# A change to a kernel

A Trainium2 kernel in Tile for eight cores. Each change is traced through the code before it is run; then its result is given, and at the end why.

## The inputs

From the reference program:

~~~python
D_MODEL = 1024
BATCH = 1
SEQ = 2048
DEPTH = 1
MIX_WIDTH = D_MODEL
HGRN_WIDTH = MIX_WIDTH // 2
HGRN_HEADS = 4
HGRN_HEAD_DIM = HGRN_WIDTH // HGRN_HEADS
GLA_VAL = MIX_WIDTH - HGRN_WIDTH
GLA_HEADS = 4
GLA_KEY = GLA_VAL // 2
GLA_DK = GLA_KEY // GLA_HEADS
GLA_DV = GLA_VAL // GLA_HEADS
GLA_RANK = 16
GLA_GATE_NORM = 16.0
IN_SIZES = (HGRN_WIDTH, HGRN_WIDTH, HGRN_WIDTH, HGRN_WIDTH,
            GLA_KEY, GLA_KEY, GLA_VAL, GLA_VAL, GLA_RANK)
IN_DIM = sum(IN_SIZES)
CHUNK = 64
D_FF = 2816
CONV_W = 3
N_MOD = 6
EPS = 1e-6
kernel_name = "hybrid_hgrn2_gla_convffn_adaln"
_first_inputs = setup_float32
_narrow_inputs = setup_float32
_drawn_inputs = setup_float32
def setup_float32(seed: int = 0) -> dict:
    key = jax.random.key(0)
    ks = jax.random.split(key, 20)
    f32 = jnp.float32
    nrm = lambda k, shape, s: jax.random.normal(k, shape, f32) * s
    L, D = DEPTH, D_MODEL
    return {
        "x": nrm(ks[0], (BATCH, SEQ, D), 1.0),
        "c": nrm(ks[1], (BATCH, D), 1.0),
        "ln1_g": 1.0 + nrm(ks[2], (L, D), 0.02),
        "ln2_g": 1.0 + nrm(ks[3], (L, D), 0.02),
        "w_ada": nrm(ks[4], (L, D, N_MOD * D), 0.5 * D ** -0.5),
        "b_ada": nrm(ks[5], (L, N_MOD * D), 0.01),
        "w_in": nrm(ks[6], (L, D, IN_DIM), D ** -0.5),
        "lb_params": nrm(ks[7], (L, HGRN_WIDTH), 0.1),
        "w_gk": nrm(ks[8], (L, GLA_RANK, GLA_KEY), GLA_RANK ** -0.5),
        "b_gk": nrm(ks[9], (L, GLA_KEY), 0.01),
        "gn_a": 1.0 + nrm(ks[10], (L, HGRN_HEAD_DIM), 0.02),
        "gn_b": 1.0 + nrm(ks[11], (L, GLA_DV), 0.02),
        "w_out": nrm(ks[12], (L, MIX_WIDTH, D), MIX_WIDTH ** -0.5),
        "w_up": nrm(ks[13], (L, D, 2 * D_FF), D ** -0.5),
        "conv_w": nrm(ks[14], (L, CONV_W, 2 * D_FF), CONV_W ** -0.5),
        "conv_b": nrm(ks[15], (L, 2 * D_FF), 0.01),
        "w_down": nrm(ks[16], (L, D_FF, D), D_FF ** -0.5),
        "lnf_g": 1.0 + nrm(ks[17], (D,), 0.02),
    }
def setup_float32(seed=0):
    import zlib
    import numpy as np
    out = dict(_first_inputs(seed))
    spreads = {}
    factors = {}
    for name, (base, spread) in spreads.items():
        noise = np.random.default_rng([zlib.crc32(name.encode()), seed]).standard_normal(out[name].shape)
        drawn = base * np.exp(spread * noise) if base else spread * noise
        out[name] = __import__('jax').numpy.asarray(drawn.astype(out[name].dtype))
    for name, factor in factors.items():
        out[name] = (out[name] * factor).astype(out[name].dtype)
    return out
def setup_float32(seed=0):
    out = dict(_narrow_inputs(seed))
    wider = {'ln1_g': 7.15,
     'ln2_g': 11.0,
     'b_ada': 5.18,
     'b_gk': 12.0,
     'gn_a': 12.0,
     'gn_b': 12.0,
     'conv_b': 12.0,
     'lnf_g': 3.23}
    for name, times in wider.items():
        mean = out[name].mean()
        out[name] = (mean + times * (out[name] - mean)).astype(out[name].dtype)
    return out
def setup_float32(seed=0):
    import zlib
    import numpy as np
    out = dict(_drawn_inputs(seed))
    spreads = {}
    factors = {'b_gk': 6.178}
    for name, (base, spread) in spreads.items():
        noise = np.random.default_rng([zlib.crc32(name.encode()), seed]).standard_normal(out[name].shape)
        drawn = base * np.exp(spread * noise) if base else spread * noise
        out[name] = __import__('jax').numpy.asarray(drawn.astype(out[name].dtype))
    for name, factor in factors.items():
        out[name] = (out[name] * factor).astype(out[name].dtype)
    return out
def setup_inputs():
    return {k: jnp.asarray(v).astype(jnp.bfloat16) for k, v in setup_float32(0).items()}
~~~

## The kernel

This version passes the check below.

~~~python
import contextlib
import math
import ml_dtypes
import numpy as np
import concourse.bass as bass
from concourse import mybir
BF = mybir.dt.bfloat16
F32 = mybir.dt.float32
U8 = mybir.dt.uint8
A = mybir.ActivationFunctionType
OP = mybir.AluOpType
RG = [list(range(8))]
EPS = 1e-6
CLAMP = 40.0
NOSYNC = mybir.DependencyInfo(mybir.DependencyClass.NoSync, mybir.DependencyReason.DATA)
SYNC = mybir.DependencyInfo(mybir.DependencyClass.Sync, mybir.DependencyReason.DATA)
def input_shard_spec():
    return {}
def _tables():
    per = np.zeros((8, 128, 8), np.float32)
    shift = np.zeros((8, 128, 128), np.float32)
    for c in range(8):
        hg = c < 4
        s = 1.0 if hg else 1.0 / 16.0
        per[c, :, 0] = 1.0 if hg else 0.0
        per[c, :, 1] = -1.0 if hg else -s
        if not hg:
            per[c, 64:, 1] = s
            per[c, :64, 2] = math.log(1.0 / 8.0)
            for i in range(64):
                shift[c, 64 + i, i] = 1.0
        per[c, :, 3] = -s
        per[c, :, 4] = 0.0 if c == 0 else 1.0
        per[c, :, 5] = 0.0 if hg else 1.0
        per[c, :, 6] = CLAMP
        per[c, :, 7] = EPS
    s_idx = np.arange(128)[:, None]
    c_idx = np.arange(128)[None, :]
    causal = ((s_idx % 64) <= c_idx[:, :64]).astype(np.uint8)
    causal = np.tile(causal, (1, 4))
    ident = np.eye(128, dtype=np.float32)
    return per, shift.astype(ml_dtypes.bfloat16), causal, ident.astype(ml_dtypes.bfloat16)
def kernel(tc, ins, outs):
    nc = tc.nc
    V, S, G, T = nc.vector, nc.scalar, nc.gpsimd, nc.tensor
    per_np, shift_np, causal_np, ident_np = _tables()
    per_d = nc.inline_tensor(per_np, name="per_core_table")
    shift_d = nc.inline_tensor(shift_np, name="shift_table")
    causal_d = nc.inline_tensor(causal_np, name="causal_table")
    ident_d = nc.inline_tensor(ident_np, name="ident_table")
    pid = nc.partition_id()
    x = ins["x"][0]
    w_in = ins["w_in"][0]
    w_out = ins["w_out"][0]
    w_up = ins["w_up"][0]
    w_down = ins["w_down"][0]
    out = outs[0][0]
    NWU = 6
    def dep(inst, on, info=SYNC):
        tc.add_manual_dep(inst.ins, on.ins.name, info, reason="order")
    def gather(dst, src, pat="R p f -> S p R f", stream=None):
        with tc.collective(replica_groups=RG, shared_outs=[dst], sems=1, stream=stream) as cc:
            (r,) = cc.sems
            inc = cc.remote_dma_broadcast_einops(dst, src, remote_sem=r, repeat=pat)
            trigger = cc.last_trigger
            cc.wait_inc(r, inc, acquire=[dst])
        return trigger
    def v3(t):
        return t[:].rearrange("p (n i) -> p n i", i=64)
    stk = contextlib.ExitStack()
    stk.enter_context(tc.block(name="main", schedule_with_timeline_sim=True))
    kp = stk.enter_context(tc.sbuf_pool(name="keep", bufs=1, side="left"))
    pp = stk.enter_context(tc.psum_pool(name="ps", bufs=1))
    def bank(tag, shape, dt=F32):
        return pp.tile(shape, dt, tag=tag, name="ps_" + tag, bufs={"pj": 3, "tA": 2}.get(tag, 1))
    ident = kp.tile([128, 128], BF, name="ident")
    per = kp.tile([128, 8], F32, name="per")
    ones_h = kp.tile([128, 128], BF, name="ones_h")
    ones_d = kp.tile([128, 128], BF, name="ones_d")
    ones_c = kp.tile([128, 1], BF, name="ones_c")
    vecA = kp.tile([128, 18], F32, name="vecA")
    gnv = kp.tile([128, 2], F32, name="gnv")
    vecT = kp.tile([128, 64], F32, name="vecT")
    cwT = kp.tile([128, 3, 44], F32, name="cwT")
    mod1 = kp.tile([128, 16], F32, name="mod1")
    mod2 = kp.tile([128, 32], F32, name="mod2")
    s2 = kp.tile([128, 8], F32, name="s2")
    gn = kp.tile([128, 1], F32, name="gn")
    gt = kp.tile([128, 1], F32, name="gtmp")
    wo = kp.tile([128, 8, 1024], BF, name="wo")
    xres = kp.tile([128, 8, 2, 130], BF, name="xres")
    x1T = kp.tile([128, 8, 2, 130], F32, name="x1T")
    h2T = kp.tile([128, 8, 2, 130], BF, name="h2T")
    oT = [kp.tile([128, 8, 130], BF, name="oT%d" % P) for P in range(2)]
    act = kp.tile([128, 22, 256], BF, name="act")
    m_h, sgn, lnq, negs, halo, m_g, c40, epsc = (per[:, i : i + 1] for i in range(8))
    sh1, sc1 = mod1[:, 0:8], mod1[:, 8:16]
    gt1, sh2, sc2, gt2 = (mod2[:, 8 * i : 8 * i + 8] for i in range(4))
    gna, gnb = gnv[:, 0:1], gnv[:, 1:2]
    ln2_g, lnf_g, b2, conv_b = vecT[:, 0:8], vecT[:, 8:16], vecT[:, 16:20], vecT[:, 20:64]
    att = contextlib.ExitStack()
    ap = att.enter_context(tc.sbuf_pool(name="att", bufs=1, side="left"))
    st = contextlib.ExitStack()
    sp_ = st.enter_context(tc.sbuf_pool(name="start", bufs=1, side="right"))
    vrowA = sp_.tile([18, 128], BF, name="vrowA")
    gnrow = sp_.tile([2, 128], BF, name="gnrow")
    vrow = sp_.tile([64, 128], BF, name="vrow")
    cwrow = sp_.tile([44, 3, 128], BF, name="cwrow")
    xo = sp_.tile([128, 2, 1024], BF, name="xo")
    wada1 = sp_.tile([128, 8, 256], BF, name="wada1")
    wada2 = sp_.tile([128, 8, 512], BF, name="wada2")
    wraw = sp_.tile([128, 8, 4, 128], BF, name="wraw")
    wr = sp_.tile([128, 8, 16], BF, name="wr")
    wgk = sp_.tile([16, 64], BF, name="wgk")
    bgk = sp_.tile([1, 64], BF, name="bgk")
    xr = sp_.tile([128, 2, 1024], BF, name="xr")
    xh = sp_.tile([4, 1024], BF, name="xh")
    shiftm = ap.tile([128, 128], BF, name="shiftm")
    causal = ap.tile([128, 4, 64], U8, name="causal")
    xv = x.rearrange("(p r i) d -> r p i d", p=4, r=8)
    wav = ins["w_ada"][0].rearrange("(k p) c -> p k c", p=128)
    wv = w_in.rearrange("(k p) c -> p k c", p=128)
    isg = pid // 4
    hh = pid % 4
    off1 = isg * 2048 + hh * 64 + (pid % (4 - isg * 3)) * 64
    def row(v):
        return v.rearrange("(r p) -> r p", p=128)
    def load_xo(a):
        for q in range(2):
            nc.sync.dma_start(out=xo[64 * q : 64 * q + 64, a, :], in_=xv[bass.ds(pid, 1), 2 * a + q, :, :])
    S.preload_act_table_set("natural_log_exp_and_others")
    nc.sync.dma_start(out=vrowA[0:8, :], in_=row(ins["c"][0]))
    S.dma_start(out=ident[:], in_=ident_d[:, :])
    load_xo(0)
    nc.sync.dma_start(out=wada1[:], in_=wav[:, :, bass.ds(pid * 256, 256)])
    S.dma_start(out=vrowA[8:16, :], in_=row(ins["ln1_g"][0]))
    S.dma_start(out=vrowA[16:18, :], in_=row(ins["b_ada"][0][bass.ds(pid * 256, 256)]))
    G.dma_start(out=per[:], in_=per_d[bass.ds(pid, 1), :, :])
    nc.sync.dma_start(out=wraw[:, :, 1, :], in_=wv[:, :, bass.ds(pid * 128 + 512, 128)])
    G.dma_start(out=wr[:], in_=wv[:, :, 3584:3600])
    G.dma_start(out=wgk[:], in_=ins["w_gk"][0][:, bass.ds(hh * 64, 64)])
    G.dma_start(out=bgk[:], in_=ins["b_gk"][0:1, bass.ds(hh * 64, 64)])
    nc.sync.dma_start(out=gnrow[0:1, :], in_=ins["gn_a"][0:1, :])
    nc.sync.dma_start(out=gnrow[1:2, :], in_=ins["gn_b"][0:1, :])
    V.memset(ones_h[:], 1.0 / 128.0)
    V.memset(ones_d[:], 1.0 / 1024.0)
    V.memset(ones_c[:], 1.0 / 1024.0)
    ones_r = ap.tile([1, 128], BF, name="ones_r")
    V.memset(ones_r[:], 1.0)
    xnT = [sp_.tile([128, 2, 8, 64], BF, name="xnT%d" % a) for a in range(2)]
    ss = sp_.tile([128, 2], F32, name="ss")
    rs = sp_.tile([128, 2], F32, name="rs")
    junk = sp_.tile([128, 1024], BF, name="junk")
    xn = sp_.tile([128, 2, 1024], BF, name="xn")
    marks = {}
    def own_x(a):
        sq = S.activation(junk[:], xo[:, a, :], A.Square, accum_out=ss[:, a : a + 1])
        if a:
            dep(sq, marks["wrT"], NOSYNC)
        S.activation(rs[:, a : a + 1], ss[:, a : a + 1], A.Ln, scale=1.0 / 1024.0, bias=epsc)
        marks["rs", a] = S.activation(rs[:, a : a + 1], rs[:, a : a + 1], A.Exp, scale=-0.5)
        marks["xn", a] = V.tensor_scalar(xn[:, a, :], xo[:, a, :], rs[:, a : a + 1], None, OP.mult)
        pt = bank("tA", [128, 8, 128], BF)
        for k in range(8):
            T.transpose(pt[:, k, :], xn[:, a, 128 * k : 128 * k + 128], ident[:])
        for q in range(2):
            marks["xnT", a] = V.tensor_copy(xnT[a][:, q, :, :], pt[:, :, 64 * q : 64 * q + 64])
    own_x(0)
    pv_ = bank("pj", [128, 18], BF)
    T.transpose(pv_[:], vrowA[:], ident[0:18, 0:18])
    V.tensor_copy(vecA[:], pv_[:])
    ce = sp_.tile([128, 8], F32, name="ce")
    cond = sp_.tile([128, 8], BF, name="cond")
    V.tensor_scalar(ce[:], vecA[:, 0:8], -80.0, None, OP.max)
    S.activation(ce[:], ce[:], A.Exp, scale=-1.0)
    V.tensor_scalar(ce[:], ce[:], 1.0, None, OP.add)
    V.reciprocal(ce[:], ce[:])
    V.tensor_tensor(cond[:], vecA[:, 0:8], ce[:], OP.mult)
    def ada(dst, wa, n, bias, tag):
        pada = bank(tag, [128, n])
        for j in range(n):
            for k in range(8):
                T.matmul(
                    pada[:, j : j + 1], wa[:, k, 128 * j : 128 * j + 128], cond[:, k : k + 1],
                    start=(k == 0), stop=(k == 7),
                )
        V.tensor_tensor(dst[:], pada[:], bias, OP.add)
    modp1 = sp_.tile([128, 2], F32, name="modp1")
    ada(modp1, wada1, 2, vecA[:, 16:18], "o")
    mod1_sent = gather(mod1[:].rearrange("p (r j) -> p r j", r=8), modp1[:], stream="mod")
    hT = {}
    def xgather(p):
        hT[p] = ap.tile([128, 8, 8, 64], BF, tag="hT", name="hT", bufs=2)
        return gather(hT[p][:], xnT[p // 2][:, p % 2, :, :], "R p k i -> S p k R i")
    dep(xgather(0), mod1_sent, NOSYNC)
    xgather(1)
    late = []
    for a in range(1, 2):
        load_xo(a)
    late.append(nc.sync.dma_start(out=wraw[:, :, 3, :], in_=wv[:, :, bass.ds(pid * 128 + (isg * 1024 + 1536), 128)]))
    late.append(nc.sync.dma_start(out=wraw[:, :, 2, :], in_=wv[:, :, bass.ds(pid * 128 + (isg * 1024 + 1024), 128)]))
    late.append(nc.sync.dma_start(out=wraw[:, :, 0, 0:64], in_=wv[:, :, bass.ds(off1, 64)]))
    late.append(nc.sync.dma_start(out=wraw[:, :, 0, 64:128], in_=wv[:, :, bass.ds(off1 + (isg * 192 + 64), 64)]))
    G.dma_start(out=shiftm[:], in_=shift_d[bass.ds(pid, 1), :, :])
    G.dma_start(out=causal[:].rearrange("p a b -> p (a b)"), in_=causal_d[:, :])
    for d in late:
        dep(d, marks["xnT", 0])
    scanm = ap.tile([128, 8, 65], F32, name="scanm")
    G.memset(scanm[:], 1.0)
    G.memset(scanm[:, :, 0:1], 0.0)
    sps = [ap.tile([128, 8, 65], F32, name="sp%d" % i) for i in range(2)]
    scs = [ap.tile([128, 4, 128], BF, name="sc%d" % i) for i in range(2)]
    qzs = [ap.tile([128, 8, 64], BF, name="qz%d" % i) for i in range(2)]
    for t in sps + scs + qzs:
        G.memset(t[:], 0.0)
    s1 = sp_.tile([128, 8], F32, name="s1")
    ns1 = sp_.tile([128, 8], F32, name="ns1")
    sh1b = sp_.tile([128, 8], BF, name="sh1b")
    prt = bank("tA", [16, 8, 128], BF)
    for k in range(8):
        T.transpose(prt[:, k, :], wr[:, k, :], ident[:])
    wrT = sp_.tile([16, 8, 128], BF, name="wrT")
    marks["wrT"] = S.copy(wrT[:, 0:4, :], prt[:, 0:4, :])
    V.tensor_copy(wrT[:, 4:8, :], prt[:, 4:8, :])
    wgkm = sp_.tile([16, 2, 64], BF, name="wgkm")
    bgk2 = sp_.tile([1, 2, 64], BF, name="bgk2")
    for i in range(2):
        G.tensor_scalar(wgkm[:, i, :], wgk[:], per[0:16, 5:6], None, OP.mult)
        G.tensor_copy(bgk2[:, i, :], bgk[:])
    mgb = sp_.tile([1, 1], BF, name="mgb")
    G.tensor_copy(mgb[:], per[0:1, 5:6])
    ws = ap.tile([128, 8, 4, 128], BF, name="ws")
    warm = bank("pj", [128, 512])
    for k in range(8):
        T.matmul(warm[:], ones_d[:], junk[:, 0:512], start=(k == 0), stop=(k == 7))
    wf = sp_.tile([128, 8, 128], BF, name="wf")
    for h in range(2):
        pe = bank("uE" if h == 0 else "uO", [128, 4, 128])
        for k in range(4):
            T.matmul(pe[:, k, :], wrT[:, 4 * h + k, :], wgkm[:].rearrange("p a b -> p (a b)"), start=True, stop=True)
        V.scalar_tensor_tensor(
            wf[:, 4 * h : 4 * h + 4, :], wraw[:, 4 * h : 4 * h + 4, 1, :], m_h, pe[:], OP.mult, OP.add
        )
    V.scalar_tensor_tensor(s1[:], sc1, 1.0, vecA[:, 8:16], OP.add, OP.mult)
    V.tensor_scalar(ns1[:], s1[:], -1.0, None, OP.mult)
    V.tensor_copy(sh1b[:], sh1)
    for k in range(8):
        if k % 3 == 1:
            S.activation(ws[:, k, 1, :], wf[:, k, :], A.Identity, scale=ns1[:, k : k + 1])
        else:
            V.tensor_scalar(ws[:, k, 1, :], wf[:, k, :], ns1[:, k : k + 1], None, OP.mult)
    bias = ap.tile([128, 4], F32, name="bias")
    bz, bz40, bg, bq = (bias[:, i : i + 1] for i in range(4))
    def shift_bias(j, src):
        pb = bank("o", [128, 1])
        for k in range(8):
            T.matmul(pb[:], src[:, k, :], sh1b[:, k : k + 1], start=(k == 0), stop=(k == 7 and j > 0))
        if j == 0:
            T.matmul(pb[:], bgk2[:].rearrange("p a b -> p (a b)"), mgb[:], start=False, stop=True)
            V.tensor_scalar(bz, pb[:], -1.0, None, OP.mult)
            V.tensor_scalar(bz40, pb[:], CLAMP, None, OP.add)
        else:
            V.tensor_copy(bias[:, j + 1 : j + 2], pb[:])
    shift_bias(0, wf[:])
    pv_ = bank("tA", [128, 2], BF)
    T.transpose(pv_[:], gnrow[:], ident[0:2, 0:2])
    V.tensor_copy(gnv[:], pv_[:])
    V.tensor_scalar(gt[:], gna, m_h, None, OP.mult)
    V.scalar_tensor_tensor(gn[:], gnb, m_g, gt[:], OP.mult, OP.add)
    def fold(k, blk):
        if k % 2:
            V.tensor_scalar(ws[:, k, blk, :], wraw[:, k, blk, :], s1[:, k : k + 1], None, OP.mult)
        else:
            S.activation(ws[:, k, blk, :], wraw[:, k, blk, :], A.Identity, scale=s1[:, k : k + 1])
    for k in range(8):
        fold(k, 3)
    shift_bias(1, wraw[:, :, 3, :])
    for k in range(8):
        fold(k, 2)
    pbv = bank("tA", [1, 128])
    for k in range(8):
        T.matmul(pbv[:], sh1b[:, k : k + 1], wraw[:, k, 2, :], start=(k == 0), stop=(k == 7))
    bvr = ap.tile([1, 128], BF, name="bvr")
    V.tensor_copy(bvr[:], pbv[:])
    for k in range(8):
        fold(k, 0)
    shift_bias(2, wraw[:, :, 0, :])
    own_x(1)
    Q = ap.tile([128, 8, 128], F32, name="Qst")
    prevT = ap.tile([128, 1], F32, name="prevT")
    V.memset(Q[:], 0.0)
    V.memset(prevT[:], 0.0)
    stage = [ap.tile([128, 8, 130], BF, name="stage%d" % P) for P in range(2)]
    G.memset(stage[0][:, 0, 0:2], 0.0)
    def piece(p):
        P = p // 2
        src = hT[p][:].rearrange("p k r i -> p k (r i)")
        sb = lambda n, dt=F32, bufs=2: ap.tile([128, 512], dt, tag=n, name=n, bufs=bufs)
        def proj(blk):
            ps = bank("pj", [128, 512])
            for k in range(8):
                mm = T.matmul(ps[:], ws[:, k, blk, :], src[:, k, :], start=(k == 0), stop=(k == 7))
            marks[p, blk] = mm
            return ps
        psz = proj(1)
        e = sb("e", bufs=1)
        S.activation(e[:], psz[:], A.Relu, scale=-1.0, bias=bz40)
        zb = sb("zb")
        V.tensor_scalar(zb[:], psz[:], bz, None, OP.add)
        S.activation(e[:], e[:], A.Exp, scale=-1.0, bias=c40)
        S.activation(e[:], e[:], A.Ln, bias=1.0)
        sp = sps[p % 2]
        V.tensor_tensor(sp[:, :, 1:65], v3(zb), v3(e), OP.max)
        cs = ap.tile([128, 8, 65], F32, tag="cs", name="cs", bufs=1)
        V.tensor_tensor_scan(
            cs[:].rearrange("p n i -> p (n i)"), scanm[:].rearrange("p n i -> p (n i)"),
            sp[:].rearrange("p n i -> p (n i)"), 0.0, OP.mult, OP.add,
        )
        d1 = ap.tile([128, 8, 65], F32, tag="d1", name="d1", bufs=2)
        V.tensor_tensor(d1[:], cs[:], cs[:, :, 33:34].to_broadcast([128, 8, 65]), OP.subtract)
        E1 = sb("E1", BF)
        S.activation(v3(E1), d1[:, :, 1:65], A.Exp, scale=sgn, bias=lnq)
        dk = sb("dk", bufs=1)
        G.tensor_tensor(v3(dk), v3(zb), d1[:, :, 0:64], OP.add)
        Ek = sb("Ek", BF)
        S.activation(Ek[:], dk[:], A.Exp, scale=m_h)
        cc = ap.tile([128, 8], F32, tag="cc", name="cc", bufs=2)
        V.tensor_tensor(cc[:, 1:8], cs[:, 1:8, 33], d1[:, 0:7, 64], OP.add)
        V.tensor_tensor(cc[:, 0:1], cs[:, 0, 33:34], prevT[:], OP.add)
        V.tensor_copy(prevT[:], d1[:, 7, 64:65])
        S.activation(cc[:], cc[:], A.Exp, scale=negs)
        psg = proj(3)
        gp = sb("gp")
        V.tensor_scalar(gp[:], psg[:], bg, -CLAMP, OP.add, OP.max)
        sg = sb("sg", bufs=1)
        S.activation(sg[:], gp[:], A.Exp, scale=-1.0)
        S.activation(sg[:], sg[:], A.Ln, bias=1.0)
        S.activation(sg[:], sg[:], A.Exp, scale=-1.0)
        sgb = sb("sgb", BF)
        G.tensor_tensor(sgb[:], gp[:], sg[:], OP.mult)
        psv = bank("pj", [128, 4, 128])
        for t in range(4):
            for k in range(8):
                T.matmul(psv[:, t, :], src[:, k, 128 * t : 128 * t + 128], ws[:, k, 2, :], start=(k == 0), stop=False)
            T.matmul(psv[:, t, :], ones_r[:], bvr[:], start=False, stop=True)
        vt = ap.tile([128, 4, 128], BF, tag="vt", name="vt", bufs=2)
        S.copy(vt[:], psv[:])
        psq = proj(0)
        qk = sb("qk", BF)
        V.scalar_tensor_tensor(qk[:], psq[:], bq, E1[:], OP.add, OP.mult)
        pss = bank("tA", [128, 512])
        T.matmul(pss[:], shiftm[:], qk[:], start=True, stop=True)
        kk = sb("kk", BF)
        V.scalar_tensor_tensor(kk[:], Ek[:], m_h, pss[:], OP.mult, OP.add)
        pkt = bank("tA", [128, 4, 128], BF)
        for j in range(4):
            T.transpose(pkt[:, j, :], kk[:, 128 * j : 128 * j + 128], ident[:])
        kT = ap.tile([128, 4, 128], BF, tag="kT", name="kT", bufs=2)
        S.copy(kT[:], pkt[:])
        qz = qzs[p % 2]
        G.tensor_copy(qz[:, :, 32:64], v3(qk)[:, :, 32:64])
        psu = [bank("uE", [128, 4, 128]), bank("uO", [128, 4, 128])]
        for n in range(8):
            b = 64 * (n % 2)
            T.matmul(psu[n % 2][:, n // 2, :], kT[b : b + 64, n // 2, :], vt[b : b + 64, n // 2, :], start=True, stop=True)
        R = ap.tile([128, 8, 128], BF, tag="R", name="R", bufs=2)
        for n in range(8):
            if n % 2:
                S.activation(R[:, n, :], Q[:, n, :], A.Identity, scale=cc[:, n : n + 1])
            else:
                G.tensor_scalar(R[:, n, :], Q[:, n, :], cc[:, n : n + 1], None, OP.mult)
            V.scalar_tensor_tensor(
                Q[:, (n + 1) % 8, :], Q[:, n, :], cc[:, n : n + 1], psu[n % 2][:, n // 2, :], OP.mult, OP.add
            )
        psc = bank("tA", [128, 4, 64])
        for j in range(4):
            for t in range(4):
                n = 2 * j + t // 2
                rhs = qz[:, n, :] if t % 2 else qk[:, 64 * n : 64 * n + 64]
                T.matmul(psc[32 * t : 32 * t + 32, j, :], kk[:, 128 * j + 32 * t : 128 * j + 32 * t + 32], rhs, start=True, stop=True)
        sc = scs[p % 2]
        for h in range(2):
            hs = slice(64 * h, 64 * h + 64)
            V.copy_predicated(sc[hs, :, hs], causal[hs, :, :], psc[hs, :, :])
        pso = bank("o", [128, 512])
        first = None
        for j in range(4):
            mm = T.matmul(
                pso[:, 128 * j : 128 * j + 128], vt[:, j, :], sc[:, j, :],
                start=(j == 0), stop=False, skip_group_check=True,
            )
            if first is None:
                first = mm
            else:
                dep(mm, first, NOSYNC)
        for n in range(8):
            T.matmul(
                pso[:, 64 * n : 64 * n + 64], R[:, n, :], qk[:, 64 * n : 64 * n + 64],
                start=False, stop=(n == 7), skip_group_check=True,
            )
        sq = sb("sq", BF, 1)
        S.activation(sq[:], pso[:], A.Square)
        psm = bank("uE", [128, 512])
        T.matmul(psm[:], ones_h[:], sq[:], start=True, stop=True)
        rr = sb("rr", bufs=1)
        S.activation(rr[:], psm[:], A.Ln, bias=epsc)
        S.activation(rr[:], rr[:], A.Exp, scale=-0.5)
        og = sb("og", BF, 1)
        V.scalar_tensor_tensor(og[:], pso[:], gn[:], rr[:], OP.mult, OP.mult)
        s0 = 4 * (p % 2)
        V.tensor_tensor(
            stage[P][:, s0 : s0 + 4, 2:130], og[:].rearrange("p (s i) -> p s i", i=128),
            sgb[:].rearrange("p (s i) -> p s i", i=128), OP.mult,
        )
        if p % 2:
            G.tensor_copy(stage[P][:, 1:8, 0:2], stage[P][:, 0:7, 128:130])
            if P == 0:
                G.tensor_copy(stage[1][:, 0, 0:2], stage[0][:, 7, 128:130])
    def exchange(P):
        with tc.collective(replica_groups=RG, shared_outs=[oT[P][:]], sems=1) as cc:
            (r,) = cc.sems
            inc = cc.remote_dma_broadcast_einops(oT[P][:], stage[P][:], remote_sem=r, rearrange="R p S f -> S p R f")
            marks["ex", P] = cc.last_trigger
            cc.wait_inc(r, inc, acquire=[oT[P][:]])
    def wout(P):
        psm = bank("pj", [128, 130])
        for m in range(8):
            px = bank("pj", [128, 130])
            for r in range(8):
                mm = T.matmul(px[:], wo[:, r, 128 * m : 128 * m + 128], oT[P][:, r, :], start=(r == 0), stop=(r == 7))
                marks.setdefault(("wout", P), mm)
            V.scalar_tensor_tensor(x1T[:, m, P, :], px[:], gt1[:, m : m + 1], xres[:, m, P, :], OP.mult, OP.add)
            sq = ap.tile([128, 130], BF, tag="sq2", name="sq2", bufs=3)
            S.activation(sq[:], x1T[:, m, P, :], A.Square)
            T.matmul(psm[:], ones_d[:], sq[:], start=(m == 0), stop=(m == 7))
        rr = ap.tile([128, 130], F32, tag="rr2", name="rr2", bufs=2)
        S.activation(rr[:], psm[:], A.Ln, bias=epsc)
        marks["rr2", P] = S.activation(rr[:], rr[:], A.Exp, scale=-0.5)
        for m in range(8):
            t = ap.tile([128, 130], BF, tag="t2", name="t2", bufs=4)
            V.tensor_tensor(t[:], x1T[:, m, P, :], rr[:], OP.mult)
            if m % 2:
                S.activation(h2T[:, m, P, :], t[:], A.Identity, scale=s2[:, m : m + 1], bias=sh2[:, m : m + 1])
            else:
                G.tensor_scalar(h2T[:, m, P, :], t[:], s2[:, m : m + 1], sh2[:, m : m + 1], OP.mult, OP.add)
        if P == 0:
            V.tensor_scalar(h2T[:, :, 0, 0:2], h2T[:, :, 0, 0:2], halo, None, OP.mult)
    piece(0)
    xgather(2)
    rest = [
        nc.sync.dma_start(out=vrow[0:8, :], in_=row(ins["ln2_g"][0])),
        nc.sync.dma_start(out=vrow[8:16, :], in_=row(ins["lnf_g"][:])),
        nc.sync.dma_start(out=vrow[16:20, :], in_=row(ins["b_ada"][0][bass.ds(pid * 512 + 2048, 512)])),
        nc.sync.dma_start(out=vrow[20:64, :], in_=row(ins["conv_b"][0])),
        nc.sync.dma_start(out=cwrow[:], in_=ins["conv_w"][0].rearrange("j (r p) -> r j p", p=128)),
        nc.sync.dma_start(out=wada2[:], in_=wav[:, :, bass.ds(pid * 512 + 2048, 512)]),
    ]
    for P in range(2):
        rest.append(nc.sync.dma_start(out=xr[:, P, :], in_=x[bass.ds(pid * 128 + 1024 * P, 128), :]))
    rest.append(nc.sync.dma_start(out=xh[0:2, :], in_=x[bass.ds((pid * 128 + 2046) % 2048, 2), :]))
    rest.append(nc.sync.dma_start(out=xh[2:4, :], in_=x[bass.ds(pid * 128 + 1022, 2), :]))
    for d in rest:
        dep(d, marks[0, 1])
    wuv = w_up.rearrange("(k p) (h f) -> p k h f", p=128, h=2)
    wdv = w_down.rearrange("(i p) d -> p i d", p=128)
    wov = w_out.rearrange("(r p) d -> p r d", p=128)
    wu = {}
    def load_wu(ci, after=None):
        wu[ci] = wp.tile([128, 8, 2, 256], BF, tag="wu", name="wu", bufs=NWU)
        for h in range(2):
            d = nc.sync.dma_start(out=wu[ci][:, :, h, :], in_=wuv[:, :, h, 256 * ci : 256 * ci + 256])
            if after is not None:
                dep(d, after)
    piece(1)
    xgather(3)
    pv_ = bank("pj", [128, 64], BF)
    T.transpose(pv_[:], vrow[:], ident[0:64, 0:64])
    V.tensor_copy(vecT[:], pv_[:])
    modp2 = sp_.tile([128, 4], F32, name="modp2")
    ada(modp2, wada2, 4, b2, "pj")
    gather(mod2[:].rearrange("p (r j) -> p r j", r=8), modp2[:], stream="mod")
    V.scalar_tensor_tensor(s2[:], sc2, 1.0, ln2_g, OP.add, OP.mult)
    pc_ = bank("pj", [128, 3, 44], BF)
    for j in range(3):
        T.transpose(pc_[:, j, :], cwrow[:, j, :], ident[0:44, 0:44])
    V.tensor_copy(cwT[:], pc_[:])
    for P in range(2):
        pt = bank("pj", [128, 8, 128], BF)
        for k in range(8):
            T.transpose(pt[:, k, :], xr[:, P, 128 * k : 128 * k + 128], ident[:])
        S.copy(xres[:, :, P, 2:130], pt[:])
    pt = bank("pj", [128, 8, 4], BF)
    for k in range(8):
        T.transpose(pt[:, k, :], xh[:, 128 * k : 128 * k + 128], ident[0:4, 0:4])
    S.copy(xres[:, :, :, 0:2], pt[:].rearrange("p k (a b) -> p k a b", a=2))
    st.close()
    wup = contextlib.ExitStack()
    wp = wup.enter_context(tc.sbuf_pool(name="wup", bufs=1, side="right", reuse_waits="tile"))
    for h in range(2):
        dep(nc.sync.dma_start(out=wo[:, 4 * h : 4 * h + 4, :], in_=wov[:, 4 * h : 4 * h + 4, :]), marks[1, 0])
    exchange(0)
    piece(2)
    for ci in range(3):
        load_wu(ci, marks[2, 1] if ci < 2 else marks["ex", 0])
    piece(3)
    for ci in range(3, NWU):
        load_wu(ci, marks["ex", 0])
    exchange(1)
    wout(0)
    wout(1)
    att.close()
    fp = stk.enter_context(tc.sbuf_pool(name="ffn", bufs=1, side="left", reuse_waits="tile"))
    def up(ci, P0, nP, early=False):
        n = 128 * nP
        for b in range(2):
            i = 2 * ci + b
            res = []
            for h in range(2):
                pu = bank("pj" if h == 0 else "tA", [128, nP, 130])
                for k in range(8):
                    T.matmul(pu[:], wu[ci][:, k, h, 128 * b : 128 * b + 128], h2T[:, k, P0 : P0 + nP, :], start=(k == 0), stop=(k == 7))
                col = 22 * h + i
                tt = lambda nm, dt: kp.tile([128, nP, 128], dt, tag="%s%d" % (nm, h), name=nm, bufs=2)
                t1 = tt("t1", F32)
                S.activation(t1[:], pu[:, :, 2:130], A.Identity, scale=cwT[:, 2, col : col + 1], bias=conv_b[:, col : col + 1])
                t2 = tt("t2", F32)
                V.scalar_tensor_tensor(t2[:], pu[:, :, 1:129], cwT[:, 1, col : col + 1], t1[:], OP.mult, OP.add)
                if early:
                    t3 = kp.tile([128, nP, 128], BF, tag="f3%d" % h, name="f3", bufs=2 * NWU)
                else:
                    t3 = tt("t3", BF)
                V.scalar_tensor_tensor(t3[:], pu[:, :, 0:128], cwT[:, 0, col : col + 1], t2[:], OP.mult, OP.add)
                res.append(t3)
            sl = kp.tile([128, nP, 128], BF, tag="sl", name="sl", bufs=2)
            si = S.activation(sl[:], res[0][:], A.Silu)
            dep(si, marks["rr2", 1])
            marks["silu"] = si
            G.tensor_tensor(act[:, i, 128 * P0 : 128 * P0 + n].rearrange("p (a i) -> p a i", i=128), sl[:], res[1][:], OP.mult)
    wd = fp.tile([128, 22, 1024], BF, name="wd")
    for ci in range(NWU):
        up(ci, 0, 1, True)
    for ci in range(NWU):
        up(ci, 1, 1)
        if ci + NWU < 11:
            load_wu(ci + NWU, marks["wout", 1])
    for ci in range(11):
        dep(nc.sync.dma_start(out=wd[:, 2 * ci : 2 * ci + 2, :], in_=wdv[:, 2 * ci : 2 * ci + 2, :]), marks["wout", 1])
    for ci in range(NWU, 11):
        up(ci, 0, 2)
    wup.close()
    op = stk.enter_context(tc.sbuf_pool(name="fin", bufs=1, side="right", reuse_waits="tile"))
    dep(S.preload_act_table_set("natural_log_exp_and_others"), marks["silu"], NOSYNC)
    for c0, subs in ((0, ((0, 0, 128), (1, 0, 64))), (192, ((1, 64, 64),))):
        ntot = sum(s[2] for s in subs)
        pts = [bank("pj", [s[2], 8, 128], BF) for s in subs]
        pssum = bank("o", [128, 2])
        for m in range(8):
            py = bank("uE" if m % 2 else "uO", [128, ntot])
            for i in range(22):
                T.matmul(py[:], wd[:, i, 128 * m : 128 * m + 128], act[:, i, c0 : c0 + ntot], start=(i == 0), stop=(i == 21))
            x2 = fp.tile([128, ntot], F32, tag="x2", name="x2", bufs=3)
            o = 0
            for P, t0, n in subs:
                V.scalar_tensor_tensor(x2[:, o : o + n], py[:, o : o + n], gt2[:, m : m + 1], x1T[:, m, P, 2 + t0 : 2 + t0 + n], OP.mult, OP.add)
                o += n
            sq = fp.tile([128, ntot], BF, tag="sq3", name="sq3", bufs=3)
            S.activation(sq[:], x2[:], A.Square)
            xl = fp.tile([128, ntot], BF, tag="xl", name="xl", bufs=3)
            V.tensor_scalar(xl[:], x2[:], lnf_g[:, m : m + 1], None, OP.mult)
            o = 0
            for s, (P, t0, n) in enumerate(subs):
                T.matmul(pssum[0:n, s : s + 1], sq[:, o : o + n], ones_c[:], start=(m == 0 and s == 0), stop=(m == 7), skip_group_check=True)
                T.transpose(pts[s][:, m, :], xl[:, o : o + n], ident[:])
                o += n
        for s, (P, t0, n) in enumerate(subs):
            rf = fp.tile([128, 1], F32, tag="rf", name="rf", bufs=3)
            S.activation(rf[0:n], pssum[0:n, s : s + 1], A.Ln, bias=epsc[0:n])
            S.activation(rf[0:n], rf[0:n], A.Exp, scale=-0.5)
            fin = fp.tile([n, 1024], BF, tag="fin", name="fin", bufs=3)
            V.tensor_scalar(fin[:], pts[s][:].rearrange("p k i -> p (k i)"), rf[0:n], None, OP.mult)
            allf = op.tile([n, 8, 1024], BF, tag="allf", name="allf", bufs=3)
            gather(allf[:], fin[:])
            rows = out[1024 * P : 1024 * P + 1024, :].rearrange("(r i) d -> i r d", r=8)
            nc.sync.dma_start(out=rows[t0 : t0 + n], in_=allf[:])
    stk.close()
~~~

## The check

Each version is built for the chip and then run in the instruction-level simulator with its race detector on. The run must end, and the outputs must be finite and agree with the reference within bounds. A version can fail by a data race, a semaphore race, a deadlock, NaN or inf, wrong values, a read of memory that it has not written, or a refusal by the build. The simulator fills memory that was never written with NaN and refuses most reads of bytes that still belong to an earlier tile. Tile gives a tile its slot at its first write; tiles of one tag take their slots in the order in which the code first writes them, while other ready work may be reordered; a deadlock over slots is found when the kernel is built.

## Change 1, to the kernel above

~~~diff
--- before.py
+++ after.py
@@ -4,6 +4,7 @@
 import numpy as np
 import concourse.bass as bass
 from concourse import mybir
+from concourse.replica_groups import get_cc_xor_peer_info
 BF = mybir.dt.bfloat16
 F32 = mybir.dt.float32
 U8 = mybir.dt.uint8
@@ -68,9 +69,11 @@
     def v3(t):
         return t[:].rearrange("p (n i) -> p n i", i=64)
     stk = contextlib.ExitStack()
-    stk.enter_context(tc.block(name="main", schedule_with_timeline_sim=True))
     kp = stk.enter_context(tc.sbuf_pool(name="keep", bufs=1, side="left"))
+    op = stk.enter_context(tc.sbuf_pool(name="fin", bufs=1, side="left"))
     pp = stk.enter_context(tc.psum_pool(name="ps", bufs=1))
+    blk = contextlib.ExitStack()
+    blk.enter_context(tc.block(name="main", schedule_with_timeline_sim=True))
     def bank(tag, shape, dt=F32):
         return pp.tile(shape, dt, tag=tag, name="ps_" + tag, bufs={"pj": 3, "tA": 2}.get(tag, 1))
     ident = kp.tile([128, 128], BF, name="ident")
@@ -509,7 +512,7 @@
     wout(0)
     wout(1)
     att.close()
-    fp = stk.enter_context(tc.sbuf_pool(name="ffn", bufs=1, side="left", reuse_waits="tile"))
+    fp = blk.enter_context(tc.sbuf_pool(name="ffn", bufs=1, side="left", reuse_waits="tile"))
     def up(ci, P0, nP, early=False):
         n = 128 * nP
         for b in range(2):
@@ -548,8 +551,31 @@
     for ci in range(NWU, 11):
         up(ci, 0, 2)
     wup.close()
-    op = stk.enter_context(tc.sbuf_pool(name="fin", bufs=1, side="right", reuse_waits="tile"))
+    def to_root(sends):
+        dsts = [allf[:] for _, allf, _ in sends]
+        with tc.collective(
+            replica_groups=RG, shared_outs=dsts, sems=len(sends), stream="root", alternate_barrier_sems=True
+        ) as cc:
+            for arm in tc.SwitchCoreId([mybir.EngineType.Pool, mybir.EngineType.SP], n=128):
+                rank = arm.logical % 8
+                root = arm.logical - rank
+                if rank:
+                    to = get_cc_xor_peer_info(arm.logical, rank)
+                    for i, (fin, allf, _) in enumerate(sends):
+                        cc.remote_dma(
+                            allf[:, rank - 1, :], fin[:], remote_sem=cc.sems[i], pid=to.peer_pid,
+                            routing_id=to.peer_routing_id, dma_engine_mask=to.peer_dma_mask,
+                        )
+                else:
+                    for i, (fin, allf, rows) in enumerate(sends):
+                        inc = sum(
+                            bin(get_cc_xor_peer_info(root + r, r).peer_dma_mask).count("1") for r in range(1, 8)
+                        )
+                        cc.wait_inc(cc.sems[i], inc, acquire=[allf[:]])
+                        nc.sync.dma_start(out=rows[:, 0, :], in_=fin[:])
+                        nc.sync.dma_start(out=rows[:, 1:8, :], in_=allf[:])
     dep(S.preload_act_table_set("natural_log_exp_and_others"), marks["silu"], NOSYNC)
+    sends = []
     for c0, subs in ((0, ((0, 0, 128), (1, 0, 64))), (192, ((1, 64, 64),))):
         ntot = sum(s[2] for s in subs)
         pts = [bank("pj", [s[2], 8, 128], BF) for s in subs]
@@ -576,10 +602,10 @@
             rf = fp.tile([128, 1], F32, tag="rf", name="rf", bufs=3)
             S.activation(rf[0:n], pssum[0:n, s : s + 1], A.Ln, bias=epsc[0:n])
             S.activation(rf[0:n], rf[0:n], A.Exp, scale=-0.5)
-            fin = fp.tile([n, 1024], BF, tag="fin", name="fin", bufs=3)
+            fin = op.tile([n, 1024], BF, tag="fin%d" % (P + t0), name="fin")
             V.tensor_scalar(fin[:], pts[s][:].rearrange("p k i -> p (k i)"), rf[0:n], None, OP.mult)
-            allf = op.tile([n, 8, 1024], BF, tag="allf", name="allf", bufs=3)
-            gather(allf[:], fin[:])
-            rows = out[1024 * P : 1024 * P + 1024, :].rearrange("(r i) d -> i r d", r=8)
-            nc.sync.dma_start(out=rows[t0 : t0 + n], in_=allf[:])
+            allf = op.tile([n, 7, 1024], BF, tag="allf%d" % (P + t0), name="allf")
+            sends.append((fin, allf, out[1024 * P : 1024 * P + 1024, :].rearrange("(r i) d -> i r d", r=8)[t0 : t0 + n]))
+    blk.close()
+    to_root(sends)
     stk.close()
~~~

### Trace

1. The hunks, in order.
   - Import: `get_cc_xor_peer_info`, used only in `to_root`.
   - Pools: `fin` (`op`) is now opened right after `keep`, `side="left"`, and lives until `stk.close()`. The block `main` moves into a separate stack `blk`, entered after `keep`, `fin` and `ps`.
   - `fp` (`ffn`) moves to `blk`.
   - The late `op` on the right, opened after `wup.close()`, is removed. `to_root` is added: one collective, `len(sends)` = 3 semaphores, stream `root`, a per-core switch on Pool and SP.
   - Tail: `fin` goes from a three-buffer tag in `ffn` to tags `fin0`, `fin1`, `fin65` in `op`. `allf` goes from `[n, 8, 1024]` to `[n, 7, 1024]` under tags `allf0`, `allf1`, `allf65`. The three gathers and three stores are replaced by `blk.close()` and `to_root(sends)`.

2. Tags and shapes. The outer loop gives `(P,t0,n)` = (0,0,128), (1,0,64), then (1,64,64). `P + t0` is 0, 1, 65, so the three tags are distinct and `bufs=1` causes no reuse. `fin[:]` is `[n,1024]`, `allf[:, rank - 1, :]` is `[n,1024]`, `rows[:, 1:8, :]` is `[n,7,1024]` and `rows[:, 0, :]` is `[n,1024]`. All shapes match.

3. Does each rank's data reach the right rows? `rows` has row index `(r i)` with 128 rows per rank, sliced `t0 : t0 + n`. Rank 1 writes slot 0, stored to r=1; rank 4 writes slot 3, stored to r=4; rank 7 writes slot 6, stored to r=7. Root stores its own `fin` at r=0. For ranks 1 to 7, XOR of the logical id with the rank gives root when root is a multiple of 8. Closed.

4. Can the semaphores be met by the wrong increment? Each send i has its own `cc.sems[i]`. Root waits for the sum of bit counts of the seven masks. The sender computes its mask with `get_cc_xor_peer_info(arm.logical, rank)`, the root with `get_cc_xor_peer_info(root + r, r)`: for `arm.logical` = root + r these are the same arguments. The count agrees if one increment comes per mask bit, which the printed lines cannot settle. The Trainium skill's page on DMA says only a full count means landed data; the code waits for the total. No fault follows.

5. Is `fin` ready when sent? `V.tensor_scalar(fin[:], ...)` is in `main`, and `blk.close()` precedes `to_root(sends)`. `fin` lives in `op`, which is still open, and the sends read a tracked tile. The destination `allf` has the same tags and pool on every core, hence the same address. `acquire=[allf[:]]` precedes the root's store. No second write to either buffer follows. Closed.

6. Are non-root outputs a fault? Only `rank == 0` stores to `out`; ranks 1 to 7 store nothing. Before, every core stored all rows. Which cores' outputs are compared is not printed, so no verdict rests on this.

7. Does moving the pool change space? The added permanent tiles per partition are three `fin` of 2048 B, 6144 B in all, and three `allf` of 7·1024·2 = 14336 B, 43008 B in all. Total 49152 B. Before, the same order of space came on the right only after `wup.close()`; `att` and `start` were already gone. Now the pool is open underneath `att`, `start` and `wup`. The sum must be formed, with tiles rounded to 32 B.

8. `keep`, per partition. The small tables and vectors, `ident` through `gt`, total 2048. Then `wo` 16384, `xres` 4160, `x1T` 8320, `h2T` 4160, `oT` 4160, `act` 11264: running total 50496. The tiles in `up`: `t1` 2·2·1024 = 4096, `t2` 4096, `t3` 2048, `f3` 2·12·256 = 6144, `sl` 1024, together 17408. `keep` = 67904 B.

9. `att`. `shiftm`, `causal`, `ones_r` 768; `hT` 2·8192 = 16384; `scanm` 2080; `sps` 4160; `scs` 2048; `qzs` 2048; `ws` 8192; `bias` 32; `bvr` 256; `Q` 4096; `prevT` 32; `stage` 4160: total 44256. Piece tiles: `e` 2048, `zb` 4096, `cs` 2080, `d1` 4160, `E1` 2048, `dk` 2048, `Ek` 2048, `cc` 64, `gp` 4096, `sg` 2048, `sgb` 2048, `vt` 2048, `qk` 2048, `kk` 2048, `kT` 2048, `R` 4096, `sq` 1024, `rr` 2048, `og` 1024: 43168. `sq2` 864, `rr2` 1088, `t2` 1152: 3104. `att` = 90528 B.

10. Right side. `wup`: one `wu` is 8·2·256·2 = 8192, times `NWU` = 6, is 49152 B. `start`: the row tiles 1536, `xo` 4096, `wada1` 4096, `wada2` 8192, `wraw` 8192, `wr`/`wgk`/`bgk` 512, `xr` 4096, `xh` 2048, `xnT` 4096, `junk` 2048, `xn` 4096, `wrT` 2048, `wf` 2048, small remainder about 832: about 47936 B.

11. Against the limit. The Trainium skill's SBUF page gives 224 KiB active less 16 KiB of descriptor scratch, about 208 KiB, 212992 B. Before: 67904 + 90528 + 49152 = 207584 B, which fits with 5408 B left; with `start` it is 206368 B. So the passing kernel is near full while `att` and `wup` are both open. After: 207584 + 49152 = 256736 B, over by 43744 B; with `start`, 255520 B. Both exceed even the full 229376 B.

12. Could `allf` take no space until it is written, after `blk.close()`? Then only the `fin` slots, 6144 B, would count in `main`: 207584 + 6144 = 213728 B, still 736 B over. Dropping the rounding recovers about 440 B, leaving it still over. It fits only if late tiles of an open lower pool, such as `fin` and the `up` tiles of `keep`, cost nothing while `att` is open. `keep` sits below `att` on the left, and `up` writes its tiles after `att.close()`; the printed lines do not show how the extents of an open pool are laid out. This leaves a way to pass.

13. Remaining places. `fp` in `blk` closes with the block, and `to_root` uses no `ffn` tile. `wup.close()` still precedes the tail. PSUM tags and bank counts are unchanged: `pj` 3, `tA` 2, `uE`, `uO`, `o`, eight banks. `remote_dma` and `nc.sync.dma_start` have SBUF or DRAM operands, legal for DMA. No crossbar transpose runs beside the remote writes. Nothing new here.

14. Weighing. The exchange itself closes: distinct slots, distinct semaphores and matching masks. The `fin` pool, however, is now held open beneath `att`, `start` and `wup`, where the kernel had about 5 KiB free, and asks for 48 KiB. With pool extents reserved for as long as the pool is open, the build finds no space before anything runs. The forecast is a refusal by the build; a pass would need pool space to be charged only at first write.

Verdict before the run: the build refuses it (chance of passing: 30 in 100).

### Result

The version was refused by the build.

~~~text
ValueError: Not enough space for pool "start" with 46.8125 kb per partition, max_allocated=0 in MemoryType.SB. There was 5.125 kb per partition left
Pool allocated at kernel.py:107
~~~

## Trying a fix

Step 11 found this fault. The message's 46.8125 kb is its 47936 B of `start`; the 5.125 kb left is what `keep`, the early `fin` pool and `att` leave. The repair keeps `fin` rows in `wo`, dead after `wout`, and opens the `allf` pool after `blk.close()`.

~~~diff
--- before.py
+++ after.py
@@ -71,5 +71,4 @@
     stk = contextlib.ExitStack()
     kp = stk.enter_context(tc.sbuf_pool(name="keep", bufs=1, side="left"))
-    op = stk.enter_context(tc.sbuf_pool(name="fin", bufs=1, side="left"))
     pp = stk.enter_context(tc.psum_pool(name="ps", bufs=1))
     blk = contextlib.ExitStack()
@@ -564,5 +563,5 @@
                     for i, (fin, allf, _) in enumerate(sends):
                         cc.remote_dma(
-                            allf[:, rank - 1, :], fin[:], remote_sem=cc.sems[i], pid=to.peer_pid,
+                            allf[:, rank - 1, :], fin, remote_sem=cc.sems[i], pid=to.peer_pid,
                             routing_id=to.peer_routing_id, dma_engine_mask=to.peer_dma_mask,
                         )
@@ -573,5 +572,5 @@
                         )
                         cc.wait_inc(cc.sems[i], inc, acquire=[allf[:]])
-                        nc.sync.dma_start(out=rows[:, 0, :], in_=fin[:])
+                        nc.sync.dma_start(out=rows[:, 0, :], in_=fin)
                         nc.sync.dma_start(out=rows[:, 1:8, :], in_=allf[:])
     dep(S.preload_act_table_set("natural_log_exp_and_others"), marks["silu"], NOSYNC)
@@ -603,9 +602,13 @@
             S.activation(rf[0:n], pssum[0:n, s : s + 1], A.Ln, bias=epsc[0:n])
             S.activation(rf[0:n], rf[0:n], A.Exp, scale=-0.5)
-            fin = op.tile([n, 1024], BF, tag="fin%d" % (P + t0), name="fin")
-            V.tensor_scalar(fin[:], pts[s][:].rearrange("p k i -> p (k i)"), rf[0:n], None, OP.mult)
-            allf = op.tile([n, 7, 1024], BF, tag="allf%d" % (P + t0), name="allf")
-            sends.append((fin, allf, out[1024 * P : 1024 * P + 1024, :].rearrange("(r i) d -> i r d", r=8)[t0 : t0 + n]))
+            fin = wo[0:n, len(sends), :]
+            V.tensor_scalar(fin, pts[s][:].rearrange("p k i -> p (k i)"), rf[0:n], None, OP.mult)
+            sends.append((fin, n, out[1024 * P : 1024 * P + 1024, :].rearrange("(r i) d -> i r d", r=8)[t0 : t0 + n]))
     blk.close()
+    op = stk.enter_context(tc.sbuf_pool(name="fin", bufs=1, side="right"))
+    sends = [
+        (fin, op.tile([n, 7, 1024], BF, tag="allf%d" % i, name="allf"), rows)
+        for i, (fin, n, rows) in enumerate(sends)
+    ]
     to_root(sends)
     stk.close()
~~~

With the early pool gone, `keep`, `att` and `start` or `wup` have the space of the passing kernel. The three `allf` tiles need 43008 B after `ffn` and `wup` have closed, which fits. `wo` has its last read in `wout(1)`, and three of its eight rows hold the results. The risk lies in the first build of `to_root`: its mask counts, its switch, and the reuse of old `wup` bytes as a remote destination. Chance of passing: 66 in 100.

The patched version was refused by the build.

~~~text
ValueError: After the barrier signal I-3226 (kernel.py:555), a core can reach the end of the program without waiting for the barrier (by arm 4 of any switch_core_id). On that path, issue one of the tc.collective's transfers or signals, or call its wait_entry_barrier.
~~~

### A second try, on top of the first

The space fault is gone: `start` now has its place and the build reaches the exchange, where a fault hidden until now shows. The message says that after the barrier signal a core can end, by arm 4, without waiting for the barrier. In `to_root` an arm with a nonzero `rank` calls `cc.remote_dma` three times, each a transfer of the collective. The `else` arm has only `cc.wait_inc`, which executes nothing and waits for data counts, and plain `nc.sync.dma_start` stores. So a root's path has no transfer, signal or entry wait; that arm 4 is such a root is likely, since no printed line maps arms to `arm.logical`. The change's own switch set this off. The root has nothing to send, so it has to call `cc.wait_entry_barrier`, with `dsts`, the collective's shared buffers, as `synchronizes`.

~~~diff
--- before.py
+++ after.py
@@ -567,4 +567,5 @@
                         )
                 else:
+                    cc.wait_entry_barrier(synchronizes=dsts)
                     for i, (fin, allf, rows) in enumerate(sends):
                         inc = sum(
~~~

Every arm now waits for the barrier: seven of eight ranks by their transfers, the root by the call. No deadlock follows, because the message places the signal before the switch, so each core signals without needing the root's wait. Data counts and space stay as they were. What remains open is whether `synchronizes` takes the list `dsts`, whether the mask bit counts equal the increments, and whether reused `wup` bytes are ordered before the remote writes. Chance of passing: 62 in 100.

The patched version passed the check.

The space message is gone without the early `fin` pool, and the barrier message without the bare root arm. The check passed, though the patched version was not run on a chip. The patch cures both faults and keeps the exchange to the root. That `synchronizes` wants `dsts` was a guess; no run shows what order it adds. The second try changed only the root's arm, so the pass bears out that arm 4 is a root. Given up are `fin`'s own tiles and an `allf` pool held open through `main`. The passing kernel's place for `op`, after `wup.close()`, has room too.

## Why change 1 failed

A pool takes its whole extent while it is open, tiles first written in the tail included, so pools open together must fit together. The space left in the message bears this out, as it matches the full sums. What protected these lines before was `op` opening after `wup.close()`, when `att` and `start` were closed.

The second refusal gives another rule: after a collective's barrier signal, every arm of a core switch has to wait for the barrier, in its arm or outside the switch, by a transfer, a signal or an explicit entry wait. The old `gather` sent from every core.

On a chip. The build refuses this version, so no program exists and nothing reaches a chip.

The trace in hindsight. The forecast was right. The sums of steps 7 to 10 decided it. Step 11 is false in two numbers, "fits with 5408 B left" and "over by 43744 B", because it took the skill page's round 208 KiB. The message gives a budget of 212832 B, so 5248 B were left before the change and the overrun with `wup` is 43904 B. With `start`, the pool that the build refused, it is 42688 B, and the "736 B over" of step 12 becomes 896 B.

Step 12 left open that late tiles of an open pool "cost nothing while `att` is open"; the refusal settles that they are charged. Steps 4 and 6 rested on lines not printed, and the pass of the patched version raised no objection there.

Step 14's "The exchange itself closes" is false: with the space fault gone, the build refused the exchange for the missing barrier wait. The trace matched slots, counts and shapes, but never asked what each arm of the switch does about the entry barrier. The "Nothing new here" of step 13 passed over it too.

To carry over. When a change opens a pool earlier or keeps it open longer, add its full size to every pool that is open at the same time, late-written tiles included, and compare with the space left at the tightest point. When it splits a collective into arms, check that every path waits for the entry barrier, in its arm or outside the switch, also the path that sends nothing.
